# A change to a kernel

A Trainium2 kernel in raw Bass. Each change is traced through the code before it is run; then its result is given, and at the end why.

## The inputs

From the reference program:

~~~python
D_MODEL = 1024
BATCH = 1
SEQ = 256
DEPTH = 1
CTX_LEN = 256
GRID_W = 64
A_HEADS = 4
A_DK = 128
A_DV = 128
A_KW = A_HEADS * A_DK
A_VW = A_HEADS * A_DV
A_CHUNK = 64
B_WIDTH = 512
HYENA_ORDER = 2
HYENA_SHORT = 3
HYENA_EMB = 33
HYENA_BANDS = (HYENA_EMB - 1) // 2
HYENA_FFN = 64
HYENA_FAST_DECAY = 0.3
HYENA_SLOW_DECAY = 1.5
HYENA_TARGET = 1e-2
HYENA_SHIFT = 0.05
HYENA_L1_EPS = 1e-6
D_FF = 2816
N_MOD = 9
RMS_EPS = 1e-6
COL_V = 0
COL_FFW = COL_V + A_VW
COL_FBW = COL_FFW + A_KW
COL_Q = COL_FBW + A_KW
COL_G = COL_Q + A_KW
COL_HY = COL_G + A_VW
COL_MERGE = COL_HY + 3 * B_WIDTH
IN_COLS = COL_MERGE + 2 * D_MODEL
DEPTH_2 = 2
Q_BLOCK = 128
RET_CHUNK = 128
NORM_EPS = 1e-6
DIFF_HEADS = 4
DIFF_HEAD_DIM = 64
DIFF_V_DIM = 2 * DIFF_HEAD_DIM
DIFF_WIDTH = DIFF_HEADS * DIFF_V_DIM
PARTIAL_ROT_DIM = DIFF_HEAD_DIM // 4
PARTIAL_ROPE_THETA = 500000.0
RET_HEADS = 4
RET_KEY_DIM = 128
RET_VAL_DIM = 128
RET_WIDTH = RET_HEADS * RET_VAL_DIM
RET_ROPE_THETA = 10000.0
def setup_inputs(seed=0):
    out = dict(first_inputs(seed))
    for name, value in second_inputs(seed + 1).items():
        if name != "x":
            out[name + "_2"] = value
    return out
def setup_inputs(seed=0):
    import zlib
    import numpy as np
    out = dict(_drawn_inputs(seed))
    spreads = {}
    factors = {'ctx': 7.348,
     'c_ctx': 5.254,
     'hgrn_lb_logits': 8.0,
     'hyena_conv_b': 5.967,
     'hyena_freq1': 4.463,
     'hyena_freq2': 6.006,
     'diff_q_norm_2': 8.0,
     'diff_k_norm_2': 8.0,
     'diff_lam_q2_2': 8.0,
     'diff_subln_2': 5.293,
     'ret_group_norm_2': 7.334,
     'gqa_q_norm_2': 8.0,
     'gqa_k_norm_2': 8.0}
    for name, (base, spread) in spreads.items():
        noise = np.random.default_rng([zlib.crc32(name.encode()), seed]).standard_normal(out[name].shape)
        drawn = base * np.exp(spread * noise) if base else spread * noise
        out[name] = __import__('jax').numpy.asarray(drawn.astype(out[name].dtype))
    for name, factor in factors.items():
        out[name] = (out[name] * factor).astype(out[name].dtype)
    return out
~~~

## The kernel

This version passes the check below. Parts that the changes do not touch are left out, as marked.

~~~python
import math
from contextlib import ExitStack
import numpy as np
import concourse.bass as bass
from concourse import mybir
F32 = mybir.dt.float32
F32R = mybir.dt.float32r
U8 = mybir.dt.uint8
ALU = mybir.AluOpType
ACT = mybir.ActivationFunctionType
AX = mybir.AxisListType.X
ds = bass.ds
P = 128
T = 256
# ... lines 15 to 33 left out
PI_SAFE = 3.1415925
N_MOD, N_WIN = 9 * D // COLS, 6144 // COLS
N_LEAD = 2 * D // COLS
N_REST = N_MOD - N_LEAD
N_UP, N_DOWN, N_BR, N_OUT = DFF // P, DFF // (P * ROWK), 512 // (P * ROWK), D // (P * ROWK)
G_MOD = 0
G_UP1 = G_MOD + N_LEAD
G_DOWN1 = G_UP1 + N_UP
G_WIN = G_DOWN1 + N_DOWN
G_PA = G_WIN + N_WIN
G_PB = G_PA + N_BR
G_OUT1 = G_PB + N_BR
G_UP2 = G_OUT1 + N_OUT
G_DOWN2 = G_UP2 + N_UP
G_LAYER = G_DOWN2 + N_DOWN
N_PROJ, N_MIN, N_MOUT = 30, MLP // COLS, MLP // (P * ROWK)
O_BR = N_PROJ
O_OUT = O_BR + 3 * N_BR
O_MIN = O_OUT + N_OUT
O_MOUT = O_MIN + N_MIN
PER_LAYER = O_MOUT + N_MOUT
PANELS = G_LAYER + LAYERS * PER_LAYER
# ... lines 56 to 62 stand in the diff
R_OUT1 = R_PB + N_BR
R_DOWN2 = R_OUT1 + N_OUT
R_LAYER = R_DOWN2 + N_DOWN
RO_BR = 0
RO_OUT = RO_BR + 3 * N_BR
RO_MOUT = RO_OUT + N_OUT
R_PER_LAYER = RO_MOUT + N_MOUT
assert PER_LAYER % UNROLL == 0 and R_PER_LAYER % 2 == 0
def columns(*sizes):
    out, at = {}, 0
    for name, n in sizes:
        out[name] = (at, n)
        at += n
    return out, at
VEC1, NV1 = columns(("c", 2 * KD), ("mod_b", 72), ("logit0", 8), ("logit1", 8), ("a_norm", 1), ("conv_w", 36),
                    ("conv_b", 12), ("hy_bias", 8), ("final", 8), ("b1", 1), ("fr1", 1), ("b2", 1), ("fr2", 1))
VEC2, NV2 = columns(("attn_norm", 8), ("mlp_norm", 8), ("dq_norm", 1), ("dk_norm", 1), ("gq_norm", 1), ("gk_norm", 1),
                    ("subln", 1), ("ret_gain", 4), ("decay", 8), ("lam_q", 2), ("lam_k", 2), ("lam_init", 1),
# ... lines 81 to 86 stand in the diff
FREQ = np.concatenate([np.arange(0, T, 4), np.arange(2, T, 4), np.arange(1, T, 2)])
def shape_constants():
    f4 = np.float32
    p = np.arange(P)
    mats = {n: np.zeros((P, k), f4) for n, (_, k) in MATS.items()}
    mats["ident"][:] = np.eye(P)
    for r in range(2 * UNROLL):
        mats["fold"][p % 32 == r, r] = 1
    mats["block64"][:] = (p[:, None] // 64 == p[None] // 64)
    mats["after"][:] = p[:, None] > p[None]
    mats["before"][:] = p[:, None] < p[None]
    def rotation(m, base, half):
        for i in range(half):
            m[base + half + i, base + i] = -1
            m[base + i, base + half + i] = 1
    for b in (0, 64):
        rotation(mats["rot_part"], b, 8)
        rotation(mats["rot_axial"], b, 16)
        rotation(mats["rot_axial"], b + 32, 16)
    rotation(mats["rot_ret"], 0, 64)
    pos = np.arange(T, dtype=f4)
    def angles(pos, dim, theta):
        inv = f4(theta) ** (-np.arange(0, dim, 2, dtype=f4) / f4(dim))
        return (pos[:, None] * inv[None, :]).astype(f4)
    tabs = {n: np.zeros((P, k), f4) for n, (_, k) in TABS.items()}
# ... lines 112 to 130 stand in the diff
    tabs["behind"][:] = np.maximum(j - i, 0).reshape(P, -1)
    masks = np.zeros((P, len(LEVELS) + 1, P), f4)
    for n, h in enumerate(LEVELS):
        same = (p[:, None] // (2 * h)) == (p[None] // (2 * h))
        first = (p // h) % 2 == 0
        masks[:, n] = same & (first[:, None] != first[None])
    masks[:, -1] = np.eye(P)
    quarter = D // 4
    omega = (1.0 / (f4(10000.0) ** (np.arange(quarter, dtype=f4) / f4(quarter)))).astype(f4)
    rows = T // 64
    ar = np.arange(rows, dtype=f4)[:, None] * omega
    ac = np.arange(64, dtype=f4)[:, None] * omega
    er = np.concatenate([np.sin(ar), np.cos(ar)], -1)
    ec = np.concatenate([np.sin(ac), np.cos(ac)], -1)
    half = KD // 2
    posemb = np.concatenate([er.T.reshape(half, P, rows).transpose(1, 0, 2).reshape(P, -1),
                             ec.T.reshape(half, P, 64).transpose(1, 0, 2).reshape(P, -1)], 1).astype(f4)
    n = 2 * T
    f = FREQ
    def dft(t):
        w = 2 * np.pi * ((t[:, None] * f[None]) % n) / n
        im = -np.sin(w)
# ... lines 153 to 174 left out
    z = np.concatenate([tt[:, None], np.cos(ang), -np.sin(ang)], -1).astype(f4)
# ... lines 176 to 180 left out
    return {
        "mats": np.concatenate([mats[k] for k in MATS], 1),
        "tabs": np.concatenate([tabs[k] for k in TABS], 1),
# ... lines 184 to 189 left out
def build(nc, stream, xT, ctxT, vec1, vec2, lbrow, hyw, mats, tabs, masks, posemb, hyc, window, zT, spectra, out):
    with ExitStack() as ctx:
# ... lines 192 to 200 left out
        big = sb("big", [P, 50, T])
        bigf = big[:].rearrange("p c t -> p (c t)")
# ... lines 203 to 214 left out
        ws = sb("ws", [P, 10880])
        ps = ctx.enter_context(nc.psum_tensor("ps", [P, 8, 512], F32))
# ... lines 217 to 226 left out
        def chunks(a, n):
            return big[:, a:a + n, :]
# ... lines 229 to 236 left out
        def mt(name):
            a = MATS[name][0]
            return mat[:, a:a + P]
        ident = mt("ident")
# ... lines 241 to 252 left out
        S = W(3072, TT, HEADS, T)
# ... lines 254 to 271 left out
        flb = scol[:, 0:4]
        KF_BANK = (6, 7, 4, 5)
        idft = W(6144, 4, T)
        Kf = W(1024, 2, 4, 512)
        dft = W(9216, TT, 512)
        ZC = (4, 8, 16)
        uT = W(5120, TT, 512)
        ptmp = uT
        Pi = W(0, 2, 512)
        Pf = bigf[:, 44 * T:48 * T].rearrange("p (a b) -> p a b", b=512)
        DQ, DK, GQ, GK, RQ, RK, RG, GT = 0, 4, 8, 12, 14, 18, 22, 26
        tab = W(0, NTABS)
        def tb(name):
            a, n = TABS[name]
            return ws[:, a:a + n]
        VD = W(NTABS, TT, 512)
        VR = W(NTABS + 1024, TT, 512)
        VG = W(NTABS + 2048, TT, P)
        tmpA = NTABS + 2304
        nsq = W(tmpA, 4, T)
        nrs = W(tmpA + 1024, 4, T)
        nrot = W(tmpA + 2048, 4, T)
# ... lines 294 to 303 stand in the diff
        def hid_src(t):
            if t == T:
                return lambda i: big[:, ds(i * ROWK, ROWK), :]
            return lambda i: big[:, ds(i * (2 * ROWK), 2 * ROWK), :].rearrange("p (k b) t -> p k (b t)", b=2)
        def chunk_src(c0):
            return lambda i: big[:, ds(i * ROWK + c0, ROWK), :]
        def halves(x, hh):
            b = x.rearrange("p (n u s) -> p n u s", u=2, s=hh)
            return b[:, :, 0], b[:, :, 1]
        gates = [flatc(MG + 12, 4), flatc(MG + 8, 4)]
        both_keys = W(6144, HEADS * TT * P)
        def block_gates(d, hh):
            if hh == 1:
                return gates[d]
            n = HEADS * TT * P // hh
            at_ = 1024 + 1024 * d + (1024 - 2 * n)
            return ws[:, at_:at_ + n]
        UP = LEVELS[::-1]
        N_SCORE = len(UP) + 3
        key_row = W(5120, HEADS * TT * P)
        def woven(flat, x, n, hh):
            two = flat[:, x * P:x * P + 2 * (HEADS * TT * P + hh)].rearrange("p (u r) -> p u r", u=2)[:, :, 0:n]
            return two.rearrange("p u (b w s) -> p u b w s", w=2, s=hh)[:, :, :, 0].rearrange("p u b s -> p b u s")
        smx = sb("smx", [P, 4, 8])
        Dm = [W(tmpA + 5120, TT, T), W(tmpA + 1024, TT, T), W(tmpA + 1536, TT, T)]
        sD = [W(tmpA + 2048, TT, T), W(tmpA + 2560, TT, T)]
        PLAIN = (DQ, DQ + 2, DK, DK + 2, GQ, GQ + 2, GK, RQ, RQ + 2, RK, RK + 2, RG, RG + 2) + tuple(range(GT, GT + 24, 2))
        N_VALUES, N_HEADS = 5, 16
        K_ORDER = (4, 5, 6, 7, 0, 1, 2, 3)
        XHALVES = ((4, 5), (6, 7), (0, 1), (2, 3))
        squares_of = [bigf[:, 8192 + n * 2048:8192 + (n + 1) * 2048].rearrange("p (b t) -> p b t", t=2 * T) for n in range(2)]
# ... lines 335 to 341 stand in the diff
        ROPE_IN = {9: 0, 11: 1, 13: 2, 14: 3, 15: 4, 17: 5}
        PAIRS = 16
        RET_SCORES, RET_OUT = (2, 4, 6, 8), (3, 5, 7, 9)
        BRANCHES = ((DQ, 0), (RQ, 8), (GQ, 16))
        BRANCH_BANKS = ((4, 5, 0, 1), (2, 3, 6, 7), (4, 5, 0, 1))
        OUT_BANKS = (2, 3, 6, 7)
        BRANCH_AT = (N_BR, N_BR + 1, 2 * N_BR, 2 * N_BR + 1, 0, 1)
        squares_c = W(NTABS, 4, T)
        per = {}
        def lsem(name, n=0):
            s = sem(name)
            per[name] = n
            return s
        landed = [sem(f"landed{i}") for i in range(SLOTS)]
        hi_done = sem("hi_done")
        lo_done = sem("lo_done")
        panel_used = sem("panel_used")
        act_hi = sem("act_hi")
        act_lo = sem("act_lo")
        vec_in = sem("vec_in")
        small_in = sem("small_in")
        v2all_in = sem("v2all_in")
# ... lines 364 to 390 left out
        dve_link = lsem("dve_link", DVE_LINKS)
        act_link = lsem("act_link", ACT_LINKS)
# ... lines 393 to 396 left out
        sums_out = lsem("sums_out", 9)
        sq_done, sum_done, rstd_done = lsem("sq_done", 8), lsem("sum_done", 2), lsem("rstd_done", 2)
        norm_scaled, norm_hi, norm_lo = lsem("norm_scaled", 16), lsem("norm_hi", 16), lsem("norm_lo", 16)
        x_free = lsem("x_free", 2)
        silu_done, hid_done = sem("silu_done"), sem("hid_done")
        res_done = lsem("res_done", 4)
        folded, summed, inv_done, inv_sq = lsem("folded", 2), lsem("summed", 2), lsem("inv_done", 2), sem("inv_sq")
        part_mean, both_logs, final_done = sem("part_mean"), sem("both_logs"), sem("final_done")
        turned_rstd, token_set = lsem("turned_rstd", 1), lsem("token_set", 1)
        xq_done = sem("xq_done")
        win_out = sem("win_out")
        lb_diff, lb_sig, lb_set = sem("lb_diff"), sem("lb_sig"), sem("lb_set")
        cf_done, cln_done, ck_done, csum_done, cdec_done, ckey_done, cst_done, cst_out = (
            sem(n) for n in ("cf_done", "cln_done", "ck_done", "csum_done", "cdec_done", "ckey_done", "cst_done",
                             "cst_out"))
        xf_done, block_done = sem("xf_done"), sem("block_done")
        keys_summed, lv_mul, lv_score, lv_sel = (sem(n) for n in ("keys_summed", "lv_mul", "lv_score", "lv_sel"))
        keys_up, row_set = sem("keys_up"), sem("row_set")
        qe_done, o_done, osq_done, osum_done, orstd_done, oa_done = (
            sem(n) for n in ("qe_done", "o_done", "osq_done", "osum_done", "orstd_done", "oa_done"))
        conv_done, fl_mm, fl_arg, fl_sin, h3_mm, win_mul, abs_done, l1_mm, kf_mm, kf_done = (
            sem(n) for n in ("conv_done", "fl_mm", "fl_arg", "fl_sin", "h3_mm", "win_mul", "abs_done", "l1_mm", "kf_mm",
                             "kf_done"))
        turn_done, uT_done, uf_mm, pf_done, y_mm, z_done = (
            sem(n) for n in ("turn_done", "uT_done", "uf_mm", "pf_done", "y_mm", "z_done"))
        gate_done, gates_added = lsem("gate_done", 6), lsem("gates_added", 2)
        gate1_done = sem("gate1_done")
        gate1_on = sem("gate1_on")
        gate_on = lsem("gate_on", 4)
# ... lines 426 to 432 stand in the diff
        sub_sq, sub_sum, sub_rs, sub_done = (lsem("sub_" + n, 1) for n in ("sq", "sum", "rs", "done"))
        gn_mean, gn_cen, gn_sq, gn_sum, gn_rs, gn_done = (
            lsem("gn_" + n, 1) for n in ("mean", "cen", "sq", "sum", "rs", "done"))
        relu_done, m_done = lsem("relu_done", N_MIN), lsem("m_done", N_MIN)
        layer_done = sem("layer_done")
        def boundary_gain(j):
            if j == 0:
                return lambda k: gains[:, 0, k:k + 1]
            return lambda k: m2(j // 2, ("attn_norm", "mlp_norm")[j % 2], k)
        def at(s, l, c, base=0):
            return l * per[s.name] + (base + c)
        def panel_loop(eng, first, count, body):
            phase = first[1] if isinstance(first, tuple) else first
            g0 = first[0] if isinstance(first, tuple) else first
            if count >= 2 * UNROLL:
                with eng.Fori(0, count // UNROLL) as i:
                    for j in range(UNROLL):
                        body(i * UNROLL + j, g0 + (i * UNROLL + j), (phase + j) % UNROLL)
            else:
                for j in range(count - count % UNROLL):
                    body(j, g0 + j, (phase + j) % UNROLL)
            for j in range(count - count % UNROLL, count):
                body(j, g0 + j, (phase + j) % UNROLL)
        def layer_panel(l, off):
            return (l * PER_LAYER + (G_LAYER + off), G_LAYER + off)
        block = ctx.enter_context(nc.Block())
        @block.sync
        def _(sp):
# ... lines 461 to 509 left out
            for b, (k, _) in enumerate(XHALVES):
# ... lines 511 to 514 left out
        def _(pool):
# ... lines 516 to 562 left out
        def _(dve):
# ... lines 564 to 570 left out
            def lstep(ins):
                link[1] += 1
                ins.then_inc(dve_link, 1)
                dve.wait_ge(dve_link, at(dve_link, link[0], link[1]))
# ... lines 575 to 600 left out
            def norm_step(k, n, src, gain, shift, dst0):
# ... lines 602 to 604 left out
                if k < KD:
                    v.scalar_tensor_tensor(tmp[:, k], src[:, k], gain(k), rstd[:, n % 2], ALU.mult, ALU.mult
# ... lines 607 to 625 left out
            def boundary(j, out0, end, add, next_low):
                gain = boundary_gain(j)
                def lows(b):
                    for k in XHALVES[b]:
                        dve.wait_ge(norm_hi, (5 + j) * KD + 2 * b + XHALVES[b].index(k) + 1)
                        v.scalar_tensor_tensor(xlo[:, k, 0:T], h[:, k], gain(k), xhi[:, k, 0:T].bitcast(F32), ALU.mult,
# ... lines 632 to 832 left out
            for d in range(2):
                for c in range(HEADS):
                    n = 4 * d + c
                    last = v.tensor_scalar(gates[d][:, c * T:(c + 1) * T], big[:, KF[d] + c], scol[:, 24 + n:25 + n],
# ... lines 837 to 891 left out
            def convolve(c0, c1):
                for c in range(c0, c1):
                    src = big[:, HY + c]
                    dst = big[:, ZC[c // 4] + c % 4]
# ... lines 896 to 910 left out
            for o in range(2):
# ... lines 912 to 928 left out
                for c in range(4):
                    if c % 2 == 0:
                        dve.wait_ge(y_mm, 2 * o + c // 2 + 1)
                    z, g = big[:, ZC[0] + c], big[:, ZC[1 + o] + c]
# ... lines 933 to 980 left out
                return add
            residual(6, G_OUT1 + N_OUT, scaled_add(mcolumn(5, 0), 0), lambda: mixed_low(N_OUT))
            norm(4, h, gcol(4), mcolumn(6, 0), 0)
            dve.wait_ge(v2all_in, 16)
            v.tensor_tensor(gains[:, 0], m1("final", 0, KD), m2(0, "attn_norm", 0, KD), ALU.mult).then_inc(final_set, 1)
            up_stage(G_UP2, 1, T)
            dve.wait_ge(hid_done, 2 * KFF)
            row_stage(G_DOWN2, N_DOWN, hid_src(T), R_DOWN2, R_DOWN2, T, begun=True, last=False)
            def down2(b):
                for k in XHALVES[b]:
                    last = v.scalar_tensor_tensor(h[:, k], ps[:, 4 + k // 2, (k % 2) * T:(k % 2 + 1) * T], gcol(7)(k), h[:, k],
                                                  ALU.mult, ALU.add)
                last.then_inc(res_done, 1)
            dve.wait_ge(final_set, 1)
            boundary(0, 9, G_DOWN2 + N_DOWN, down2, lambda: low(G_LAYER, G_LAYER % SLOTS))
            for l in range(LAYERS):
                link[0], link[1] = l, 0
                def low_next(i):
                    low(l * PER_LAYER + (G_LAYER + i + 1), (G_LAYER + i + 1) % SLOTS)
                def head_scale(n):
                    c, w, gain = ROPES[n][:3]
                    dve.wait_ge(rp_rs, at(rp_rs, l, n + 1))
# ... lines 1003 to 1015 stand in the diff
                def evict(i):
                    dve.wait_ge(panel_used, l * PER_LAYER + (G_LAYER + i + 1))
                    out2 = chunks(PLAIN[i - N_VALUES], 2)
                    v.tensor_tensor(out2, ps[:, i % 2].rearrange("p (c t) -> p c t", t=T),
                                    rstd[:, 0].unsqueeze(1).to_broadcast([P, 2, T]), ALU.mult).then_inc(proj_out, 1)
                def first_scales():
                    dve.wait_ge(inv_sq, 1)
                    v.tensor_tensor(nsq[:, 2], ps[:, 7, 0:T], nsq[:, 1], ALU.mult).then_inc(part_mean, 1)
                    dve.wait_ge(both_logs, 1)
                    v.tensor_tensor(rstd[:, 0], rstd[:, 1], nsq[:, 3], ALU.mult).then_inc(inv_done, 1)
                def finish_first():
                    for k in range(KD):
                        last = v.scalar_tensor_tensor(h[:, k], h[:, k], m1("final", k), rstd[:, 1], ALU.mult, ALU.mult)
                    last.then_inc(final_done, 1)
                def lam_parts():
                    v.tensor_tensor(scol[:, 32:34], m2(l, "lam_q", 0, 2), m2(l, "lam_k", 0, 2), ALU.mult).then_inc(lam_mul, 1)
                    v.tensor_tensor(scol[:, 34:35], m2(l, "subln"), m2(l, "one_less"), ALU.mult)
                def lam_whole():
                    dve.wait_ge(lam_exp, at(lam_exp, l, 1))
                    lstep(v.tensor_tensor(scol[:, 36:37], scol[:, 39:40], scol[:, 38:39], ALU.subtract))
                    v.tensor_scalar(scol[:, 40:48], scol[:, 48:56], -1.0, None, ALU.mult)
                    v.tensor_tensor(scol[:, 36:37], scol[:, 36:37], m2(l, "lam_init"), ALU.subtract).then_inc(lam_set, 1)
                    dve.wait_ge(lam_set, at(lam_set, l, 1))
                dve.wait_ge(tab_in, 16)
                def decay(g):
                    arg = Dm[g % 3].rearrange("p u t -> p (u t)")
                    lstep(v.tensor_scalar(arg, tb("ahead"), scol[:, 40 + g:41 + g], None, ALU.mult))
                    v.scalar_tensor_tensor(arg, tb("behind"), scol[:, 44 + g:45 + g], arg, ALU.mult, ALU.add).then_inc(rt_arg, 1)
                for i in range(N_HEADS):
                    if i > N_VALUES:
                        if i == N_VALUES + 1:
# ... lines 1047 to 1069 left out
                def top(n):
                    dve.wait_ge(sc_mm, at(sc_mm, l, n + 1))
                    st = stats(n)
                    lstep(v.tensor_reduce(st[:, 0:2], ps[:, 2:4, 0:T], AX, ALU.max, negate=True))
                    v.tensor_scalar(st[:, 2:4], st[:, 0:2], 0.125, None, ALU.mult).then_inc(sc_max, 1)
                def weights(n):
                    dve.wait_ge(sc_exp, at(sc_exp, l, n + 1))
                    st, e = stats(n), ew[n % 2]
                    lstep(v.reciprocal(st[:, 6:8], st[:, 4:6]))
                    if n < 8:
                        lstep(v.tensor_tensor(st[:, 7:8], st[:, 7:8], scol[:, 36:37], ALU.mult))
                        lstep(v.tensor_scalar(e[:, 0], e[:, 0], st[:, 6:7], None, ALU.mult))
# ... lines 1082 to 1105 left out
                def subln_scale():
                    dve.wait_ge(sub_rs, at(sub_rs, l, 1))
                    v.scalar_tensor_tensor(flatc(DQ, 4), flatc(DQ, 4), scol[:, 34:35], nrs.rearrange("p c t -> p (c t)"),
                                           ALU.mult, ALU.mult).then_inc(sub_done, 1)
                def centre():
                    dve.wait_ge(gn_mean, at(gn_mean, l, 1))
                    for b in range(2):
                        last = v.scalar_tensor_tensor(flatc(RQ + 2 * b, 2), ps[:, 4 + b], -1.0 / P, flatc(RQ + 2 * b, 2),
                                                      ALU.mult, ALU.add)
                    last.then_inc(gn_cen, 1)
                def group_scale():
                    dve.wait_ge(gn_rs, at(gn_rs, l, 1))
                    for g in range(HEADS):
                        last = v.scalar_tensor_tensor(big[:, RQ + g], big[:, RQ + g], m2(l, "ret_gain", g), nrot[:, g],
                                                      ALU.mult, ALU.mult)
                    lstep(last)
# ... lines 1122 to 1147 left out
                v.tensor_tensor(flatc(RQ, 4), flatc(RQ, 4), flatc(RG, 4), ALU.mult).then_inc(gn_done, 1)
# ... lines 1149 to 1170 left out
                def gated_last(b):
# ... lines 1172 to 1175 left out
                    lstep(gated(2, b))
# ... lines 1177 to 1245 left out
        def _(act):
# ... lines 1247 to 1253 left out
            def lstep(ins):
                link[1] += 1
                ins.then_inc(act_link, 1)
                act.wait_ge(act_link, at(act_link, link[0], link[1]))
# ... lines 1258 to 1268 left out
            def boundary(j):
                gain = boundary_gain(j)
                def high(b):
                    act.wait_ge(res_done, 4 * j + b + 1)
                    for k in XHALVES[b]:
                        a.activation(xhi[:, k, 0:T], h[:, k], ACT.Identity, scale=gain(k)).then_inc(norm_hi, 1)
# ... lines 1275 to 1484 left out
            act.dma_start(tab, tabs).then_inc(tab_in, 16)
# ... lines 1486 to 1498 left out
            for l in range(LAYERS):
# ... lines 1500 to 1522 left out
                def head_square(n):
                    act.wait_ge(proj_out, at(proj_out, l, (7, 9, 11, 12)[n] - N_VALUES))
                    c, w = ROPES[n][:2]
                    a.activation(nsq[:, 0:w], chunks(c, w), ACT.Square).then_inc(rp_sq, 1)
                def head_rms(n):
                    w = ROPES[n][1]
                    act.wait_ge(rp_sum, at(rp_sum, l, n + 1))
                    if n:
                        act.wait_ge(rp_n, at(rp_n, l, n))
                    rms(nrs[:, 0:w], ps[:, 2:4].rearrange("p b (c t) -> p (b c) t", t=T)[:, 0:w], 64, 0, lstep
                        ).then_inc(rp_rs, 1)
                for i in range(N_HEADS):
                    if i < N_VALUES:
# ... lines 1536 to 1562 left out
                def attended(p):
                    act.wait_ge(pv_mm, at(pv_mm, l, p + 1))
                    a.activation(big[:, DQ + p if p < 4 else GQ + p - 4], ps[:, 7, 0:T], ACT.Identity
                                 ).then_inc(pv_out, 1)
                def retained(f):
                    act.wait_ge(rt_pv, at(rt_pv, l, f + 1))
                    a.activation(big[:, RQ + f], ps[:, 5, 0:T], ACT.Identity).then_inc(rt_out, 1)
# ... lines 1570 to 1577 left out
                for n in range(PAIRS):
# ... lines 1579 to 1583 left out
                    if n == 11:
                        act.wait_ge(sub_sum, at(sub_sum, l, 1))
                        rms(nrs, ps[:, 4:6].rearrange("p b (c t) -> p (b c) t", t=T), P, 1, lstep).then_inc(sub_rs, 1)
                    if n == 12:
                        act.wait_ge(gn_cen, at(gn_cen, l, 1))
                        a.activation(squares_c, chunks(RQ, 4), ACT.Square).then_inc(gn_sq, 1)
                    if n == 13:
                        act.wait_ge(gn_sum, at(gn_sum, l, 1))
                        rms(nrot, ps[:, 4:6].rearrange("p b (c t) -> p (b c) t", t=T), P, 1, lstep).then_inc(gn_rs, 1)
# ... lines 1593 to 1596 left out
                    if n == PAIRS - 1:
                        act.wait_ge(proj_out, at(proj_out, l, N_PROJ - N_VALUES))
# ... lines 1599 to 1606 left out
                    if n == 9:
                        act.wait_ge(pv_out, at(pv_out, l, 4))
                        a.activation(squares_c, chunks(DQ, 4), ACT.Square).then_inc(sub_sq, 1)
# ... lines 1610 to 1623 left out
                def square(i, g, s):
                    j = (s - mfirst[1]) % UNROLL
                    act.wait_ge(relu_done, at(relu_done, l, 1) + i)
                    a.activation(big[:, ds(i * 2, 2), :].rearrange("p c t -> p (c t)"), rtmp[j % 2], ACT.Square
# ... lines 1628 to 1640 left out
        def _(pe):
            mm = nc.tensor.matmul
            def product(out, w_hi, w_lo, x_hi, x_lo, first, last):
                mm(out, w_hi, x_hi, start=first, stop=False, skip_group_check=True)
                mm(out, w_hi, x_lo, start=False, stop=False, skip_group_check=True)
                return mm(out, w_lo, x_hi, start=False, stop=last, skip_group_check=True)
            def feature_panel(s, outs, x0, t, of=(0, 1)):
                for c in of:
# ... lines 1649 to 1654 left out
            def token_panel(s, outs, x0, n, beside=None):
                for u, out in enumerate(outs):
                    for k in range(KD):
                        x = slice(x0 + u * P, x0 + (u + 1) * P)
                        c = slice(k * COLS, k * COLS + n)
# ... lines 1660 to 1663 left out
            def row_panel(s, r, outs, t, first, last, by_banks=False, beside=None, order=range(KD)):
                for n, j in enumerate(order):
                    out, opens = outs[j]
                    for k in range(ROWK):
                        w = slice(k * D + j * P, k * D + (j + 1) * P)
# ... lines 1669 to 1675 left out
            def streamed(s, outs, x0, t, base, token=False, order=range(KD)):
                for n, k in enumerate(order):
                    pe.wait_ge(norm_lo, base + (n + 1))
                    for c, (out, opens) in enumerate(outs):
                        w = slice(k * COLS, (k + 1) * COLS) if token else slice(k * COLS + c * P, k * COLS + (c + 1) * P)
                        x = slice(x0 + c * P, x0 + (c + 1) * P) if token else slice(x0, x0 + t)
# ... lines 1682 to 1685 left out
            def boundary_sums(j):
                pe.wait_ge(folded, j + 1)
                for n in range(2 if j == 0 else 1):
                    last = mm(ps[:, 6 + n, 0:T], ones[:], squares_of[n][:, 0, 0:T], start=True, stop=True)
                last.then_inc(summed, 1)
            def last_panel(s, outs, t, beside=lambda: None, behind=lambda: None):
                for k in range(KD):
                    for c, (out, opens) in enumerate(outs):
                        w = slice(k * COLS + c * P, k * COLS + (c + 1) * P)
# ... lines 1695 to 1722 left out
            def norm_sum(n, bank, b, sq):
                pe.wait_ge(sq_done, sq)
                for k in (2 * b, 2 * b + 1):
                    x = bigf[:, (n % 2) * 2048 + k * T:(n % 2) * 2048 + (k + 1) * T]
                    last = mm(ps[:, bank, 0:T], ones[:], x, start=k == 0, stop=k == KD - 1, skip_group_check=True)
# ... lines 1728 to 1746 left out
            def halves_of(b):
                return [ps[:, b, 0:T], ps[:, b, T:2 * T]]
            pe.wait_ge(c_silu, 1)
            def mod_product(n, panel):
                i, j = divmod(n, UNROLL)
                at_ = C_AT - 2 * j
                for k in range(KD):
                    q = 32 * (k % 4)
                    last = mm(ps[q:q + 32, mod_bank(i), 0:COLS], cst[:, k, at_:at_ + 32], panel[:, k * COLS:(k + 1) * COLS],
# ... lines 1756 to 1770 left out
            def turn(i):
# ... lines 1772 to 1781 left out
                for c in range(2):
                    last = mm(ps[:, turn_bank(i), 8 * c:8 * c + 8], mrow[:, i % 2, c * P:(c + 1) * P], fold, start=True, stop=True)
                last.then_inc(mod_turned, 1)
            def filter_layer(n):
# ... lines 1786 to 1789 left out
                for q in range(2):
                    r = slice(64 * q, 64 * q + 64)
                    last = mm(ps[r, 5, 0:T], (hw1, hw2)[n][r], (zfeat, h2)[n][r], start=True, stop=True)
                last.then_inc(fl_mm, 1)
            def taps(o, u):
# ... lines 1795 to 1801 left out
                for d in range(2):
                    r = slice(64 * d, 64 * d + 64)
                    last = mm(ps[:, KF_BANK[2 * u + d]], h2[r, u * P:(u + 1) * P], hw3[r, o * 512:(o + 1) * 512], start=True, stop=True)
                last.then_inc(h3_mm, 1)
            def tap_sums(o):
                pe.wait_ge(abs_done, o + 1)
                pe.wait_ge(win_mul, 2 * o + 2)
                for u in range(TT):
                    last = mm(ps[:, 5], ones[:], ksum[:, u * 512:(u + 1) * 512], start=u == 0, stop=u == 1)
                last.then_inc(l1_mm, 1)
            def spectrum(o, ms):
                for m in ms:
# ... lines 1814 to 1820 left out
                    if m % 2 == 0:
                        for q, x in enumerate((keven, kodd)):
                            e = (m + q) * 64
                            last = mm(ps[64 * q:64 * q + 64, bank], fdft[:, e:e + 64], x, start=True, stop=True)
                    else:
                        for u in range(TT):
                            e = 256 + u * 256 + (m // 2) * P
                            last = mm(ps[:, bank], fdft[:, e:e + P], kern[:, 0, u * 512:(u + 1) * 512], start=u == 0, stop=u == 1)
                    last.then_inc(kf_mm, 1)
            def first_sum(n):
                pe.wait_ge(const_set, 3)
                pe.wait_ge(squares_folded, 3 * (n + 1))
                mm(ps[:, 2 + n, 0:T], ones[:], first_squares[n][:, 0:T], start=True, stop=True).then_inc(sum_done, 1)
# ... lines 1834 to 1849 left out
            for i in range(N_UP):
# ... lines 1851 to 1855 left out
                if i == 0:
                    pe.wait_ge(mod_copied, LEAD_GROUPS)
                    for k in range(KD):
                        pe.wait_ge(norm_lo, 2 * (k + 1))
                        for c, out in enumerate(up_out(i)):
                            w = slice(k * COLS + c * P, k * COLS + (c + 1) * P)
# ... lines 1862 to 1892 left out
            def win(i):
# ... lines 1894 to 1898 left out
                if i >= 6:
                    last = feature_panel(s, halves_of(bank), 0, T)
                else:
# ... lines 1902 to 1911 left out
                    else:
                        last = feature_panel(s, halves_of(bank), 0, T)
# ... lines 1914 to 1917 left out
            for d, order in enumerate(("after", "before")):
# ... lines 1919 to 1923 left out
                mm(ps[:, far], mt(order), lgc[:, far], start=True, stop=True)
                mm(ps[:, near], mt(order), lgc[:, near], start=True, stop=False)
                mm(ps[:, near], ones[:], lgc[:, far], start=False, stop=True).then_inc(csum_done, 1)
                win(N_FIRST + 2 * d + 1)
                pe.wait_ge(ckey_done, d + 1)
                for g in range(HEADS):
                    for u in range(TT):
                        last = mm(ps[:, 2 + d, g * P:(g + 1) * P], sc[d][:, u, g * P:(g + 1) * P], Vc[:, u, g * P:(g + 1) * P],
# ... lines 1932 to 1937 left out
            for n in range(N_SCORE):
# ... lines 1939 to 1951 left out
                for x in range(HEADS * TT):
                    g, u = divmod(x, TT)
                    d = n - len(UP) - 1
                    if n < len(UP):
                        last = mm(ps[:, bank + u, g * P:(g + 1) * P], key_row[:, x * P:(x + 1) * P],
                                  woven(ws[:, 7168:], x, P, UP[n]), start=True, stop=True)
                    elif n == len(UP):
                        last = mm(ps[:, bank + u, g * P:(g + 1) * P], both_keys[:, x * P:(x + 1) * P], q[:, x * P:(x + 1) * P],
                                  start=True, stop=True)
                    elif u == d:
                        last = mm(ps[:, bank, g * P:(g + 1) * P], flatc(KF[d], 4)[:, x * P:(x + 1) * P], QG[d][:, 2 * g + 1 - d],
# ... lines 1963 to 1968 left out
            for g in range(HEADS):
                for u in range(TT):
                    mm(halves_of(4 + g // 2)[g % 2], Vx[:, u, g * P:(g + 1) * P], S[:, u, g], start=u == 0 and g % 2 == 0,
                       stop=False, skip_group_check=True)
            pe.wait_ge(qe_done, 1)
            for g in range(HEADS):
                for d in range(2):
                    last = mm(halves_of(4 + g // 2)[g % 2], s0[d][:, g], EMf[d][:, g * T:(g + 1) * T], start=False,
# ... lines 1977 to 1979 left out
            for o in range(2):
                if o == 0:
                    pe.wait_ge(conv_done, 1)
                for c in range(4):
                    if o and c % 2 == 0:
                        pe.wait_ge(z_done, c // 2 + 1)
                    for u in range(TT):
                        last = nc.tensor.transpose(ps[:, u, c * P:(c + 1) * P], big[:, ZC[0] + c, u * P:(u + 1) * P], ident)
                last.then_inc(turn_done, 1)
                if o == 0:
                    pe.wait_ge(osq_done, 1)
                    for g in range(HEADS):
                        last = mm(halves_of(6 + g // 2)[g % 2], ones[:], EMf[0][:, g * T:(g + 1) * T], start=True, stop=True)
                    last.then_inc(osum_done, 1)
                pe.wait_ge(uT_done, o + 1)
                for m in range(4):
                    for u in range(TT):
                        last = mm(ps[:, m], dft[:, u, m * P:(m + 1) * P], uT[:, u], start=u == 0, stop=u == 1)
# ... lines 1998 to 2001 left out
                def inverse(m, c):
                    f = (Pf, Pi)[m // 2][:, m % 2, c * P:(c + 1) * P]
                    return mm(halves_of(6 + c // 2)[c % 2], f, idft[:, m], start=m == 0 and c % 2 == 0, stop=m == 3,
# ... lines 2005 to 2024 left out
            for l in range(LAYERS):
                def turn_rstd():
                    pe.wait_ge(inv_done, 2 * l + 1)
                    for u in range(TT):
                        last = mm(ps[:, 5, 2 * u:2 * u + 2], rstd[0:1, 0, u * P:(u + 1) * P], ones[0:1, 0:2], start=True, stop=True)
                    last.then_inc(turned_rstd, 1)
                def lam_sums():
                    pe.wait_ge(lam_mul, at(lam_mul, l, 1))
                    mm(ps[:, 4, 0:2], ones[:], scol[:, 32:34], start=True, stop=True).then_inc(lam_mm, 1)
                def proj(i):
                    pe.wait_ge(lo_done, l * PER_LAYER + (G_LAYER - N_LEAD + i + 1))
                    if 4 <= i < N_VALUES + 2:
                        pe.wait_ge(value_out, at(value_out, l, i - 3 if i < 6 else i - 1))
                    elif i >= N_VALUES + 2:
                        pe.wait_ge(proj_out, at(proj_out, l, i - 1 - N_VALUES))
                    s, j = (G_LAYER + i) % UNROLL, i if i < 4 else i % 2
                    if i == 0:
                        last = streamed(s, opened(halves_of(j)), 0, COLS, (5 + 2 * l) * KD, token=True, order=K_ORDER)
                    elif i < N_VALUES:
                        n = COLS if i < 4 else P
                        beside = {2: lambda: boundary_sums(0), 3: turn_rstd}.get(i) if l == 0 else None
                        last = token_panel(s, [ps[:, j, 0:n], ps[:, j, COLS:COLS + n]], 0, n, beside)
                    elif i < N_PROJ - 1:
                        last = feature_panel(s, halves_of(j), 0, T)
                    else:
                        last = last_panel(s, opened(halves_of(j)), T)
                    last.then_inc(panel_used, 1)
                def head_sums(n):
                    c, w = ROPES[n][:2]
                    pe.wait_ge(rp_sq, at(rp_sq, l, n + 1))
# ... lines 2055 to 2071 stand in the diff
                        boundary_sums(2 * l)
                    if l and i == 2:
# ... lines 2074 to 2081 stand in the diff
                    if n == 0:
                        pe.wait_ge(rp_done, at(rp_done, l, 2))
                    else:
                        pe.wait_ge(sc_exp, at(sc_exp, l, n))
                    if n == 8:
                        pe.wait_ge(rp_done, at(rp_done, l, 4))
                    hd, u = divmod(n, 2)
                    qc, kc = (DQ + hd, DK + hd) if n < 8 else (GQ + hd - 4, GK + (hd - 4) // 2)
                    for m in range(2):
                        r = slice(64 * m, 64 * m + 64)
                        last = mm(ps[:, 2 + m, 0:T], big[r, qc, u * P:(u + 1) * P], big[r, kc], start=True,
                                  stop=True)
                    last.then_inc(sc_mm, 1)
                def turn_weights(n):
                    pe.wait_ge(sc_w, at(sc_w, l, n + 1))
                    if n >= 1:
                        pe.wait_ge(sc_wT, at(sc_wT, l, n))
                    for x in range(2 if n < 8 else 4):
                        m, k = divmod(x, 2)
                        last = nc.tensor.transpose(ps[:, 6, x * P:(x + 1) * P], ew[n % 2][:, m, k * P:(k + 1) * P], ident)
                    last.then_inc(sc_turn, 1)
                def attend(p):
                    pe.wait_ge(sc_wT, at(sc_wT, l, 2 * p + 2))
                    if p >= 1:
                        pe.wait_ge(pv_out, at(pv_out, l, p))
                    for m in range(1 if p < 4 else 2):
                        for k in range(TT):
# ... lines 2109 to 2113 left out
                            last = mm(out_, val, wT[p % 2][:, m, k], start=k == 0, stop=k == TT - 1)
                    last.then_inc(pv_mm, 1)
                def retention_scores(g):
                    if g == 0:
                        pe.wait_ge(rp_done, at(rp_done, l, len(ROPES)))
                    else:
                        pe.wait_ge(rt_mul, at(rt_mul, l, g))
                    for u in range(TT):
                        last = mm(halves_of(4)[u], big[:, RK + g, u * P:(u + 1) * P], big[:, RQ + g], start=True, stop=True)
                    last.then_inc(rt_mm, 1)
                def retain(f):
# ... lines 2125 to 2127 left out
                    for u in range(TT):
                        last = mm(ps[:, 5, 0:T], VR[:, u, f * P:(f + 1) * P], sD[f % 2][:, u], start=u == 0, stop=u == TT - 1)
                    last.then_inc(rt_pv, 1)
                rl = l * R_PER_LAYER + R_LAYER
                def branch(n, i):
                    off = n * N_BR + i
                    pe.wait_ge(lo_done, layer_panel(l, O_BR + off)[0] - (N_LEAD - 1))
                    pe.wait_ge(act_lo, rl + RO_BR + off + 1)
                    outs = [(halves_of(BRANCH_BANKS[n][j // 2])[j % 2], j % 2 == 0) for j in range(KD)]
                    row_panel((G_LAYER + O_BR + off) % UNROLL, R_LAYER + RO_BR + off, outs, T, i == 0, i == N_BR - 1,
                              n == 2 and i == N_BR - 1).then_inc(panel_used, 1)
                def head_norm_sums(src, signal):
                    for x in range(4):
                        last = mm(halves_of(4 + x // 2)[x % 2], ones[:], src[:, x], start=True, stop=True)
                    last.then_inc(signal, 1)
                scores(0)
                for n in range(PAIRS):
                    i = N_HEADS + n
                    if i < N_PROJ:
                        proj(i)
                    else:
                        if i == N_PROJ:
                            pe.wait_ge(gn_rs, at(gn_rs, l, 1))
                            pe.wait_ge(proj_out, at(proj_out, l, N_PROJ - N_VALUES))
                        branch(0, i - N_PROJ)
# ... lines 2153 to 2160 stand in the diff
                        retention_scores(RET_SCORES.index(n))
                    if n in RET_OUT:
                        retain(RET_OUT.index(n))
                    if n == 10:
                        pe.wait_ge(sub_sq, at(sub_sq, l, 1))
                        pe.wait_ge(rt_out, at(rt_out, l, HEADS))
                        head_norm_sums(squares_c, sub_sum)
                    if n == 11:
                        pe.wait_ge(sub_rs, at(sub_rs, l, 1))
                        head_norm_sums(chunks(RQ, 4), gn_mean)
                    if n == 12:
                        pe.wait_ge(gn_sq, at(gn_sq, l, 1))
                        head_norm_sums(squares_c, gn_sum)
                attend(7)
                pe.wait_ge(pv_out, at(pv_out, l, 8))
                branch(1, 0)
                branch(1, 1)
                pe.wait_ge(gate_done, at(gate_done, l, 1))
                branch(2, 0)
                branch(2, 1)
                outs = [(halves_of(OUT_BANKS[j // 2])[j % 2], j % 2 == 0) for j in range(KD)]
                row_stage(layer_panel(l, O_OUT), N_OUT, rl + RO_OUT, R_LAYER + RO_OUT, outs, T, by_banks=True, order=K_ORDER)
                mfirst = layer_panel(l, O_MIN)
                def up(i, g, s):
# ... lines 2185 to 2187 left out
                    outs = halves_of((s - mfirst[1]) % 4)
# ... lines 2189 to 2231 left out
    at = np.cumsum([0, 512, 512, 512, 512, 512, 512, 512, 512, 128, 128, 3072])
# ... lines 2233 to 2275 left out
~~~

## The check

Each version is built for the chip and then run in the instruction-level simulator with its race detector on. The run must end, and the outputs must be finite and agree with the reference within bounds. A version can fail by a data race, a semaphore race, a deadlock, NaN or inf, wrong values, a read of memory that it has not written, or a refusal by the build. The simulator fills memory that was never written with NaN and refuses most reads of bytes that still belong to an earlier tile.

## Change 1, to the kernel above

~~~diff
--- before.py
+++ after.py
@@ -56,7 +56,7 @@
 REST_FROM = 8
 N_GROUP, LEAD_GROUPS = N_MOD // UNROLL, N_LEAD // UNROLL
 C_AT = 2 * (UNROLL - 1)
-DVE_LINKS, ACT_LINKS = 64, 6
+DVE_LINKS, ACT_LINKS = 68, 6
 R_DOWN1 = 0
 R_PA = R_DOWN1 + N_DOWN
 R_PB = R_PA + N_BR
@@ -81,6 +81,8 @@
                     ("one_less", 1))
 MATS, NMATS = columns(("ident", P), ("block64", P), ("after", P), ("before", P), ("rot_part", P), ("rot_axial", P),
                       ("rot_ret", P), ("fold", 2 * UNROLL))
+SWAP8 = [i ^ 8 if i < 16 else i for i in range(32)]
+SWAP16 = [i ^ 16 for i in range(32)]
 TABS, NTABS = columns(("cos_part", T), ("sin_part", T), ("cos_axial", T), ("sin_axial", T), ("cos_ret", T),
                       ("sin_ret", T), ("ahead", TT * T), ("behind", TT * T))
 HYC, NHYC = columns(("dft", TT * 512), ("fold_dft", 768), ("idft", 4 * T))
@@ -112,19 +114,19 @@
     a = angles(pos, 16, 500000.0)
     tabs["cos_part"][:] = 1
     for b in (0, 64):
-        for h in (0, 8):
+        for h, sign in ((0, -1), (8, 1)):
             tabs["cos_part"][b + h:b + h + 8] = np.cos(a).T
-            tabs["sin_part"][b + h:b + h + 8] = np.sin(a).T
+            tabs["sin_part"][b + h:b + h + 8] = sign * np.sin(a).T
     for off, q in ((0, np.repeat(np.arange(T // 64), 64)), (32, np.tile(np.arange(64), T // 64))):
         a = angles(q.astype(f4), 32, 10000.0)
         for b in (0, 64):
-            for h in (0, 16):
+            for h, sign in ((0, -1), (16, 1)):
                 tabs["cos_axial"][b + off + h:b + off + h + 16] = np.cos(a).T
-                tabs["sin_axial"][b + off + h:b + off + h + 16] = np.sin(a).T
+                tabs["sin_axial"][b + off + h:b + off + h + 16] = sign * np.sin(a).T
     a = angles(pos, 128, 10000.0)
-    for h in (0, 64):
+    for h, sign in ((0, 1), (64, -1)):
         tabs["cos_ret"][h:h + 64] = np.cos(a).T
-        tabs["sin_ret"][h:h + 64] = np.sin(a).T
+        tabs["sin_ret"][h:h + 64] = sign * np.sin(a).T
     j = (np.arange(TT)[None, :, None] * P + p[:, None, None])
     i = np.arange(T)[None, None, :]
     tabs["ahead"][:] = np.maximum(i - j, 0).reshape(P, -1)
@@ -294,10 +296,9 @@
         ew = [W(tmpA, 2, T), W(tmpA + 512, 2, T)]
         wT = [W(tmpA + 3072, 2, TT, T), W(tmpA + 4096, 2, TT, T)]
         rtmp = [W(tmpA, 2 * T), W(tmpA + 512, 2 * T)]
-        ROPES = ((DQ, 4, "dq_norm", "rot_part", "cos_part", "sin_part"), (DK, 4, "dk_norm", "rot_part", "cos_part", "sin_part"),
-                 (GQ, 4, "gq_norm", "rot_axial", "cos_axial", "sin_axial"),
-                 (GK, 2, "gk_norm", "rot_axial", "cos_axial", "sin_axial"),
-                 (RQ, 4, None, "rot_ret", "cos_ret", "sin_ret"), (RK, 4, None, "rot_ret", "cos_ret", "sin_ret"))
+        ROPES = ((DQ, 4, "dq_norm", SWAP8, "cos_part", "sin_part"), (DK, 4, "dk_norm", SWAP8, "cos_part", "sin_part"),
+                 (GQ, 4, "gq_norm", SWAP16, "cos_axial", "sin_axial"), (GK, 2, "gk_norm", SWAP16, "cos_axial", "sin_axial"),
+                 (RQ, 4, None, None, "cos_ret", "sin_ret"), (RK, 4, None, None, "cos_ret", "sin_ret"))
         def hid_chunk(i, t):
             w = t // T
             return big[:, ds(i * w, w), :].rearrange("p c t -> p (c t)")
@@ -335,7 +336,6 @@
         N_FIRST = 8
         BESIDE = tuple(range(N_FIRST + 7, N_WIN - 2))
         SUM_AFTER = {7: 0, 9: 1, 11: 2, 12: 3}
-        ROT_AFTER = {8: (0, 0), 10: (1, 0), 12: (2, 0), 13: (3, 0), 14: (4, 14), 16: (5, 16)}
         SQUARE_AFTER = {6: 0, 8: 1, 10: 2, 11: 3}
         RMS_AFTER = SUM_AFTER
         SCALE_IN = {8: 0, 10: 1, 12: 2, 13: 3}
@@ -426,7 +426,7 @@
         proj_out, value_out = lsem("proj_out", N_PROJ - N_VALUES), lsem("value_out", N_VALUES)
         lam_mul, lam_mm, lam_exp, lam_set = (lsem("lam_" + n, 1) for n in ("mul", "mm", "exp", "set"))
         rp_sq, rp_sum, rp_rs = (lsem("rp_" + n, 4) for n in ("sq", "sum", "rs"))
-        rp_n, rp_rot, rp_done = lsem("rp_n", 4), lsem("rp_rot", 6), lsem("rp_done", 6)
+        rp_n, rp_done = lsem("rp_n", 4), lsem("rp_done", 6)
         sc_mm, sc_max, sc_exp, sc_w, sc_turn, sc_wT = (lsem("sc_" + n, 16) for n in ("mm", "max", "exp", "w", "turn", "wT"))
         pv_mm, pv_out = lsem("pv_mm", 8), lsem("pv_out", 8)
         rt_arg, rt_dec, rt_mm, rt_mul, rt_pv, rt_out = (lsem("rt_" + n, 4) for n in ("arg", "dec", "mm", "mul", "pv", "out"))
@@ -1003,13 +1003,20 @@
                     v.scalar_tensor_tensor(flatc(c, w), flatc(c, w), m2(l, gain), nrs[:, 0:w].rearrange("p c t -> p (c t)"),
                                            ALU.mult, ALU.mult).then_inc(rp_n, 1)
                 def head_rope(n):
-                    c, w, _, _, cs_, sn = ROPES[n]
+                    c, w, gain, swap, cs_, sn = ROPES[n]
                     x = chunks(c, w)
-                    dve.wait_ge(rp_rot, at(rp_rot, l, n + 1))
+                    if gain:
+                        dve.wait_ge(rp_n, at(rp_n, l, n + 1))
+                    else:
+                        dve.wait_ge(proj_out, at(proj_out, l, (14, 16)[n - 4] - N_VALUES))
                     def wide(name):
                         return tb(name).unsqueeze(1).to_broadcast([P, w, T])
-                    v.tensor_tensor(nrot[:, 0:w], ps[:, 4:6].rearrange("p b (c t) -> p (b c) t", t=T)[:, 0:w], wide(sn),
-                                    ALU.mult)
+                    if swap:
+                        lstep(v.stream_shuffle(nrot[:, 0:w], x, swap))
+                        v.tensor_tensor(nrot[:, 0:w], nrot[:, 0:w], wide(sn), ALU.mult)
+                    else:
+                        for to, of in ((slice(64, 128), slice(0, 64)), (slice(0, 64), slice(64, 128))):
+                            v.tensor_tensor(nrot[to, 0:w], x[of], wide(sn)[of], ALU.mult)
                     lstep(v.tensor_tensor(x, x, wide(cs_), ALU.mult))
                     v.tensor_tensor(flatc(c, w), flatc(c, w), nrot[:, 0:w].rearrange("p c t -> p (c t)"), ALU.add
                                     ).then_inc(rp_done, 1)
@@ -2055,17 +2062,6 @@
                     for x in range(w):
                         last = mm(halves_of(2 + x // 2)[x % 2], mt("block64"), nsq[:, x], start=True, stop=True)
                     last.then_inc(rp_sum, 1)
-                def head_rotate(n, out):
-                    c, w, gain, rot = ROPES[n][:4]
-                    if gain:
-                        pe.wait_ge(rp_n, at(rp_n, l, n + 1))
-                    else:
-                        pe.wait_ge(proj_out, at(proj_out, l, out - N_VALUES))
-                    if n:
-                        pe.wait_ge(rp_done, at(rp_done, l, n))
-                    for x in range(w):
-                        last = mm(halves_of(4 + x // 2)[x % 2], mt(rot), big[:, c + x], start=True, stop=True)
-                    last.then_inc(rp_rot, 1)
                 for i in range(N_HEADS):
                     proj(i)
                     if l and i == 1:
@@ -2074,8 +2070,6 @@
                         turn_rstd()
                     if i == 3:
                         lam_sums()
-                    if i in ROT_AFTER:
-                        head_rotate(*ROT_AFTER[i])
                     if i in SUM_AFTER:
                         head_sums(SUM_AFTER[i])
                 def scores(n):
@@ -2153,8 +2147,6 @@
                     if n + 1 < PAIRS:
                         scores(n + 1)
                     turn_weights(n)
-                    if i in ROT_AFTER:
-                        head_rotate(*ROT_AFTER[i])
                     if n % 2 and n > 1:
                         attend(n // 2 - 1)
                     if n in RET_SCORES:
~~~

### Trace

1. Hunks in order.
   - `DVE_LINKS` goes from 64 to 68, the per-layer stride of `dve_link`.
   - `SWAP8` and `SWAP16` are new 32-entry masks.
   - `sin_part` and `sin_axial` get sign -1 on the first half and +1 on the second. `sin_ret` gets +1 on rows 0-63 and -1 on rows 64-127.
   - The fourth field of `ROPES` becomes a mask or None.
   - `ROT_AFTER` and `rp_rot` are removed.
   - `head_rope` waits on `rp_n` or `proj_out`, and builds `nrot` from SBUF instead of PSUM banks 4-5.
   - `head_rotate` and its two calls leave the PE stream.

2. Link count. The new `lstep(v.stream_shuffle(nrot[:, 0:w], x, swap))` runs only where `swap` is set, that is n = 0, 1, 2, 3. That gives four extra increments per layer, and 64 + 4 = 68. The wait value is `l*68 + c`, and `link[0], link[1] = l, 0` resets c for each layer. The other branch adds no link. The count agrees.

3. Rotation by 8. The old matrix gave out[i] = -x[i+8] and out[i+8] = x[i] within rows b..b+15, for b = 0 and 64.
   - `SWAP8` maps i to i^8 for i < 16. It is its own inverse, so the direction of the mask does not matter.
   - With sin negative on rows b..b+7 and positive on b+8..b+15, the products match.
   - The 32-row mask also swaps rows 32-47 and 96-111. `tabs` starts as zeros and `sin_part` is filled only at b = 0 and 64, so those products are zero and cosine stays 1. The result is right.

4. Rotations by 16 and 64. The axial table fills rows b+off+h with off 0 and 32, so each 32-row quadrant holds one pair of halves of 16. `SWAP16` exchanges them, with sign -1 then +1, as `rotation(..., 16)` did. For retention, the first trip writes rows 64-127 from x[0:64] times sin rows 0-63, sign +1, which is out[64+i] = x[i]·sin. The second writes rows 0-63 from x[64:128] times rows 64-127, sign -1, which is -x[64+i]·sin. The sign must follow the source row here, because the table is sliced with `of`, and it does.

5. Operand legality. Does either half-tile multiply hit the Vector quadrant hazard? The Trainium skill's VectorE page concerns two SBUF inputs that start in different quadrants. Here `x[of]` and `wide(sn)[of]` both start at 0 or both at 64; only the output is displaced. The shuffle has one input, and the same page lists an fp32 SBUF rate for it. Its moves stay inside a quadrant. Shapes are [128, w, 256] on both sides, with w 4 or 2. No illegal operand appears.

6. Ordering inside `head_rope`. In the masked branch the shuffle is waited for through `lstep` before `nrot` is multiplied in place. The product by cosine is then issued and waited for. Does that also cover the unwaited `nrot` multiply? VectorE is a strict FIFO and its next operation starts after the pipe empties, so the later cosine operation's completion stands behind the earlier one's. In the None branch the two multiplies read x just before `x = x * cos` overwrites it. This is write-after-read on one in-order engine; the hazard that page warns of is a read after a write, and no such read goes unwaited. The same holds for `nrot` between ropes: the add of rope 3 reads it, rope 4 then writes it on the same engine.

7. Waits that replace `rp_rot`. For n = 0..3, `rp_n` n+1 is raised by `head_scale(n)` on the same engine. SCALE_IN puts scales at 8, 10, 12, 13 and ROPE_IN puts ropes at 9, 11, 13, 14, so each precedes its rope. For n = 4, 14 - 5 = 9 counts `evict(5)` to `evict(13)`. RQ and RQ+2 stand at `PLAIN` indices 7 and 8, panels 12 and 13. For n = 5, 11 counts to `evict(15)`; RK stands at 9 and 10, panels 14 and 15. Ropes run at 15 and 17. The calls lie in lines 1047 to 1069 and 1122 to 1147, left out; the counts leave room provided each panel is evicted by one iteration after its own.

8. What else did the removed PE waits order? `head_rotate(2)` at i = 12 waited for `rp_n` 3 before `head_sums(3)` overwrote bank 2. Can `head_sums(3)` now overtake ACT's `head_rms(2)`? It still waits for `rp_sq` 4, raised by `head_square(3)`. Both ACT calls fall at 11. Their order is in lines left out, but `head_square(3)` overwrites `nsq`, which PE reads in `head_sums(2)`, and among the printed waits only `rp_sum` in `head_rms(2)` protects that. With the rms first, as that reuse demands, its PSUM read precedes the increment. Sums 1 and 2 follow squares at 8 and 10, after rms calls at 7 and 9.

9. `scores(0)` writes banks 2-3 while waiting only for `rp_done` 2. Formerly `head_rotate(3)` and its `rp_n` 4 stood before it. Is `head_rms(3)` done reading? PE passes `proj(15)` first, which waits for `proj_out` 15-1-5 = 9, that is `evict(13)`. The visible guard `if i > N_VALUES` begins at 6 while `evict(5)` must supply the first count, so iteration i points to `evict(i - 1)`, which puts `evict(13)` in iteration 14. `head_scale(3)` in iteration 13 has by then waited for `rp_rs` 4, behind the rms read. The chain closes on that reading. Lines 1047 to 1069 are left out, so it is not shown outright.

10. Banks 4-5. The next writer is `retention_scores(0)` at n = 2, gated by `rp_done` 6, and `retain` writes bank 5 at n = 3. Readers before them are those of `lam_sums` and `turn_rstd`. `lam_whole` waits for `lam_exp`, and the old rotation of panel 8 already needed those reads finished earlier in the stream; the new first writer is far later and behind all six ropes.

11. Consumers and cycles. `scores` still waits for `rp_done` 2 and then 4, and `retention_scores` for 6. Rope 5 falls at 17, n = 1, ahead of PE's wait at n = 2. PE lost waits and DVE gained only waits on its own earlier work, so no new cycle forms. `nrot` overlaps `sD`, which is first written after retention scores exist, behind all ropes. The printed lines hold no remaining use of `rp_rot`, and `ROPES[n][:2]` and `[:3]` still unpack.

12. Weighing. Signs, masks, link count and operands agree with the old arithmetic. The riskiest new access is the write of banks 2-3 by `scores(0)` against ACT's `head_rms(3)`; it is closed by `pe.wait_ge(proj_out, at(proj_out, l, i - 1 - N_VALUES))` in `proj(15)`, given the inferred eviction order. Next come the unwaited write-after-read pairs on x and `nrot`, closed by in-order issue. The forecast is a pass, with a bank race as the likeliest alternative.

Verdict before the run: it passes the check (chance of passing: 84 in 100).

### Result

The version failed with a data race.

~~~text
RaceCondition: Single-core race (core 0)
WRITE(ws) without proper synchronization with prior op READ(ws) which is DVE instruction #712, but this WRITE is only synchronized with DVE instructions through #711.
Prior Instruction I-2129 : DVE TensorTensor wait:S[dve_link]>=10 out=[dt.float32@big_set+3072:[[12800, 128], [1, 512]]] in=[dt.float32@big_set+3072:[[12800, 128], [1, 512]], dt.float32@ws_set+6912:[[10880, 128], [1, 512]]] op=AluOpType.add  update:S[rp_done]++1
Current Instruction I-2138 : DVE TensorTensor wait:S[proj_out]>=9 out=[dt.float32@ws_set+703232:[[10880, 64], [1, 1024]]] in=[dt.float32@big_set+3584:[[12800, 64], [1, 1024]], dt.float32@ws_set+1280:[[10880, 64], [0, 4], [1, 256]]] op=AluOpType.mult 
~~~

## Trying a fix

The prior read is rope 3's `ALU.add` of `nrot` (`ws` offset 6912 = `tmpA` + 2048), behind `dve_link` 10. The refused write is rope 4's first half multiply: 703232 = 64·10880 + 6912, behind `proj_out` 9. That count ends at `evict(13)`, and the message shows it does not cover add #712. Formerly `head_rotate` waited for `rp_done` n before raising `rp_rot`; deleting it removed the ordering that step 6 replaced by in-order issue. `head_rope` must wait for the preceding `rp_done` before writing `nrot`, which serves every rope. The None branch repeats the slip: both multiplies read `x`, then the cosine product overwrites it unwaited. One `lstep` on the second multiply covers both, adding two links per layer: 68 + 2 = 70.

~~~diff
--- before.py
+++ after.py
@@ -57,5 +57,5 @@
 N_GROUP, LEAD_GROUPS = N_MOD // UNROLL, N_LEAD // UNROLL
 C_AT = 2 * (UNROLL - 1)
-DVE_LINKS, ACT_LINKS = 68, 6
+DVE_LINKS, ACT_LINKS = 70, 6
 R_DOWN1 = 0
 R_PA = R_DOWN1 + N_DOWN
@@ -1005,4 +1005,6 @@
                 def head_rope(n):
                     c, w, gain, swap, cs_, sn = ROPES[n]
+                    if n:
+                        dve.wait_ge(rp_done, at(rp_done, l, n))
                     x = chunks(c, w)
                     if gain:
@@ -1017,5 +1019,6 @@
                     else:
                         for to, of in ((slice(64, 128), slice(0, 64)), (slice(0, 64), slice(64, 128))):
-                            v.tensor_tensor(nrot[to, 0:w], x[of], wide(sn)[of], ALU.mult)
+                            last = v.tensor_tensor(nrot[to, 0:w], x[of], wide(sn)[of], ALU.mult)
+                        lstep(last)
                     lstep(v.tensor_tensor(x, x, wide(cs_), ALU.mult))
                     v.tensor_tensor(flatc(c, w), flatc(c, w), nrot[:, 0:w].rearrange("p c t -> p (c t)"), ALU.add
~~~

A pass is expected. Each rope now waits for the preceding add before reusing `nrot`, and ropes 4 and 5 finish reading `x` before overwriting it. Both waits concern earlier DVE work, so they add no cycle. The count is exact at 70 because only two ropes take the None branch. The main remaining risk is a race hidden by the first, such as `scores(0)` against ACT's reads of banks 2-3, whose order rests partly on left-out lines. Chance of passing: 84 in 100.

The patched version passed the check.

The pass confirms that the two waits together suffice. The `rp_done` wait removes the reported fault; the new `lstep(last)` on the second half multiply concerns `x`, which the message does not report, and was not tested alone. The patched version was not run on a chip. The cause's "which serves every rope" is too wide: `if n:` leaves rope 0 out, and `rp_n` already orders ropes 1 and 2.

## Why change 1 failed

The rule comes from the message: a write over bytes that an earlier DVE instruction read needs a wait or an explicit drain covering that read, even on one engine. Before the change, `rp_rot` carried that order from PE to DVE.

By the held model of the Trainium skill's VectorE page (no vendor document describes it), the refused write is held: its output starts in quadrant 2, the printed Vector outputs before it in quadrant 0. So by that model only the checker objects. The cosine product of ropes 4 and 5 is held by the same model, because its inputs start in quadrant 0 after a multiply whose inputs start in quadrant 2.

The trace in hindsight. Step 6 went wrong. It reached the pair, "rope 4 then writes it on the same engine", and closed it because "VectorE is a strict FIFO and its next operation starts after the pipe empties". Issue order was taken for a wait. The skill's VectorE page itself adds that a next operation that is not held starts earlier, and the step applied no held test.

The removed `if n: pe.wait_ge(rp_done, at(rp_done, l, n))` showed that the passing kernel ordered each rope behind the one before. Steps 7 and 8 took up the removed waits and never named this one.

Step 6 also dismissed the overwrite of `x` by the cosine product, which the patched version orders too. Step 12 repeated the closure and named a PSUM bank race as the likeliest alternative; the message reports SBUF.

Masked ropes 1 and 2 differ: rope 1 waits for `rp_n` 2, raised by a scale at 10 after rope 0 at 9, and rope 2 for `rp_n` 3, raised at 12 after rope 1 at 11. For rope 3, the scale and rope 2 both fall at 13, and their order is in lines left out.

To carry over. When a change deletes cross-engine waits, check each buffer that is written again for an explicit drain or a completion wait, direct or through another engine, that covers its last reader, the wait being either on that reader or, for a compute reader, on a later compute instruction of the same engine, since this race detector does not accept Vector issue order for a write after a read.
